# A change to a kernel

A Trainium2 kernel in raw Bass. Each change is traced through the code before it is run; then its result is given, and at the end why.

## The inputs

From the reference program:

~~~python
D_MODEL = 1024
BATCH = 1
SEQ = 512
DEPTH = 2
GRID_W = 64
CTX_LEN = 256
HEAD_DIM = 64
MIX_WIDTH = D_MODEL
ATT_WIDTH = MIX_WIDTH // 2
RET_WIDTH = MIX_WIDTH // 4
FOURIER_WIDTH = MIX_WIDTH - ATT_WIDTH - RET_WIDTH
ATT_Q_HEADS = ATT_WIDTH // HEAD_DIM
ATT_KV_HEADS = ATT_Q_HEADS // 4
ATT_GROUP = ATT_Q_HEADS // ATT_KV_HEADS
KV_WIDTH = ATT_KV_HEADS * HEAD_DIM
WINDOW = 128
BLOCK = 128
RET_HEADS = RET_WIDTH // HEAD_DIM
RET_CHUNK = 128
FOURIER_GROUPS = 4
FOURIER_DIM = FOURIER_WIDTH // FOURIER_GROUPS
PROJ_SIZES = (ATT_WIDTH, KV_WIDTH, KV_WIDTH, RET_WIDTH, RET_WIDTH, RET_WIDTH, RET_WIDTH, RET_WIDTH, FOURIER_WIDTH)
PROJ_WIDTH = ATT_WIDTH + 2 * KV_WIDTH + 5 * RET_WIDTH + FOURIER_WIDTH
D_FF = 4 * D_MODEL
N_MOD = 6
ROPE_BASE = 10000.0
EPS = 1e-6
NEG_INF = -1e30
kernel_name = 'hybrid_parallel_heads_dit_block'
_drawn_inputs = setup_inputs
def setup_inputs(seed: int = 0) -> dict:
    key = jax.random.key(seed)
    ks = jax.random.split(key, 20)
    f32 = jnp.float32
    def nrm(k, shape, scale):
        return jax.random.normal(k, shape, f32) * scale
    base_logit = jnp.asarray(np.log(2.0 ** (5 + np.arange(RET_HEADS)) - 1.0), f32)
    return {
        'x': nrm(ks[0], (BATCH, SEQ, D_MODEL), 1.0),
        'c': nrm(ks[1], (BATCH, D_MODEL), 1.0),
        'ctx': nrm(ks[2], (BATCH, CTX_LEN, D_MODEL), 1.0),
        'c_ctx': nrm(ks[3], (D_MODEL,), 1.0),
        'w_mod': nrm(ks[4], (DEPTH, D_MODEL, N_MOD * D_MODEL), 0.5 * D_MODEL ** -0.5),
        'b_mod': nrm(ks[5], (DEPTH, N_MOD * D_MODEL), 0.01),
        'norm1_g': 1.0 + nrm(ks[6], (DEPTH, D_MODEL), 0.01),
        'norm2_g': 1.0 + nrm(ks[7], (DEPTH, D_MODEL), 0.01),
        'w_in': nrm(ks[8], (DEPTH, D_MODEL, PROJ_WIDTH), D_MODEL ** -0.5),
        'w_out': nrm(ks[9], (DEPTH, MIX_WIDTH, D_MODEL), MIX_WIDTH ** -0.5),
        'q_norm_g': 1.0 + nrm(ks[10], (DEPTH, HEAD_DIM), 0.01),
        'k_norm_g': 1.0 + nrm(ks[11], (DEPTH, HEAD_DIM), 0.01),
        'attn_sink': nrm(ks[12], (DEPTH, ATT_Q_HEADS), 0.5),
        'ret_decay_logit': base_logit[None, None, :] + nrm(ks[13], (DEPTH, 2, RET_HEADS), 0.1),
        'ret_gn_g': 1.0 + nrm(ks[14], (DEPTH, RET_WIDTH), 0.01),
        'fourier_w': nrm(ks[15], (DEPTH, FOURIER_GROUPS, FOURIER_DIM, FOURIER_DIM), FOURIER_DIM ** -0.5),
        'w_ff1': nrm(ks[16], (DEPTH, D_MODEL, D_FF), D_MODEL ** -0.5),
        'w_ff2': nrm(ks[17], (DEPTH, D_FF, D_MODEL), D_FF ** -0.5),
    }
def setup_inputs(seed=0):
    import zlib
    import numpy as np
    out = dict(_drawn_inputs(seed))
    spreads = {}
    factors = {'norm1_g': 8.0,
     'norm2_g': 8.0,
     'q_norm_g': 8.0,
     'k_norm_g': 8.0,
     'attn_sink': 8.0,
     'ret_gn_g': 8.0}
    for name, (base, spread) in spreads.items():
        noise = np.random.default_rng([zlib.crc32(name.encode()), seed]).standard_normal(out[name].shape)
        drawn = base * np.exp(spread * noise) if base else spread * noise
        out[name] = jnp.asarray(drawn.astype(out[name].dtype))
    for name, factor in factors.items():
        out[name] = (out[name] * factor).astype(out[name].dtype)
    return out
~~~

## The kernel

This version passes the check below. Parts that the changes do not touch are left out, as marked.

~~~python
import concourse.bass as bass
from concourse import mybir
from contextlib import ExitStack
P = 128
D, DEPTH, LAT, CTX = 1024, 2, 512, 256
KT = D // P
NT, NL = (LAT + CTX) // P, LAT // P
COLS = LAT + CTX
HD = 64
PROJ = 2304
GROUPS = [(0, 512), (512, 512), (1024, 512), (1536, 512), (2048, 256)]
DFF = 4096
CHUNK = 4
NCHUNK = DFF // P // CHUNK
UE = 1024
UP, UO, UF = 18, 8, 64
UL = UP + UO + UF
NMOD = 48
MCH = 512
NST = 5
EPS = 1e-6
T_ID, T_MPREV, T_MNEXT, T_BLOCK, T_ROPE = 0, 128, 256, 384, 512
T_TMP = T_ROPE + NL * 256
TMP_DPOS, TMP_DNEG, TMP_MPOS, TMP_MNEG, TMP_C, TMP_S, TMP_IDX = 0, 128, 256, 384, 512, 640, 768
TMP_W = 772
TABLE = T_TMP + TMP_W
def proj_tiles(layer):
    out = []
    for g, (_, n) in enumerate(GROUPS):
        for t in range(NT):
            if layer == DEPTH - 1 and t >= NL and g in (0, 3, 4):
                continue
            out.append((g, t, 256 if (layer == DEPTH - 1 and t >= NL and g == 1) else n))
    return out
def build(nc, a):
    fp32, f32r, bf16 = mybir.dt.float32, mybir.dt.float32r, mybir.dt.bfloat16
    ALU, ACT, AX = mybir.AluOpType, mybir.ActivationFunctionType, mybir.AxisListType.X
    stack = ExitStack()
    def sb(name, shape, dt=fp32):
        return stack.enter_context(nc.sbuf_tensor(name, shape, dt))
    def overlay(*plans):
        got = []
        for n, plan in enumerate(plans):
            inner = ExitStack()
            target = stack if n == len(plans) - 1 else inner
            got.append([target.enter_context(nc.sbuf_tensor(*p)) for p in plan])
            inner.close()
        return got
    X = sb("X", [P, KT, COLS])
    (rs,), (Ahi, Alo) = overlay(
        [("ret_scratch", [P, 6, 512], fp32)],
        [("Ahi", [P, KT, COLS], f32r), ("Alo", [P, KT, COLS], f32r)])
    (Xin, rows, maskf, modst), (Zs, Zc), (SD,), (Pb, PTs, AO, _, PThi, PTlo, qbhi, qblo, khi, klo, vhi, vlo), (Hhi, Hlo, tmpt), (Pq, Pk, Pr, Pg, Pu) = overlay(
        [("Xin", [P, NT, D], fp32), ("rows", [P, 2, P], fp32), ("maskf", [P, 2, P], fp32),
         ("modst", [P, NST, UE], fp32)],
        [("Zs", [P, 2, 2, LAT], fp32), ("Zc", [P, 2, 2, CTX], fp32)],
        [("SD", [P, 2, NT, 2, P], fp32)],
        [("Pb", [P, 2, 640], fp32), ("PTs", [P, 2, 640], fp32), ("AO", [P, 512], fp32), ("skip_Pk", [P, NT, 512], fp32),
         ("PThi", [P, 2, 640], f32r), ("PTlo", [P, 2, 640], f32r), ("qbhi", [P, 2, 4, P], f32r), ("qblo", [P, 2, 4, P], f32r),
         ("khi", [P, COLS], f32r), ("klo", [P, COLS], f32r), ("vhi", [P, NT, P], f32r), ("vlo", [P, NT, P], f32r)],
        [("Hhi", [P, 2, CHUNK, COLS], f32r), ("Hlo", [P, 2, CHUNK, COLS], f32r), ("tmpt", [P, 1536], fp32)],
        [("Pq", [P, NT, 512], fp32), ("Pk", [P, NT, 512], fp32), ("Pr", [P, NT, 512], fp32),
         ("Pg", [P, NT, 512], fp32), ("Pu", [P, NT, 256], fp32)])
    PG = [Pq, Pk, Pr, Pg, Pu]
    (Rt, Tb, Ab, sqb, macc), (outs,), (_, _, scr), (qT, kT, rqT, rkT) = overlay(
        [("Rt", [P, COLS], fp32), ("Tb", [P, 2, COLS], fp32), ("Ab", [P, 2, COLS], fp32), ("sqb", [P, 2, COLS], fp32),
         ("macc", [P, 2, 512], fp32)],
        [("outs", [P, NL, D], fp32)],
        [("skip_q", [P, 4, COLS], fp32), ("skip_k", [P, COLS], fp32), ("scr", [P, 3, 512], fp32)],
        [("qT", [P, 4, COLS], fp32), ("kT", [P, COLS], fp32), ("rqT", [P, 2, COLS], fp32), ("rkT", [P, 2, COLS], fp32)])
# ... lines 71 to 76 left out
    identb = sb("identb", [P, P], bf16)
    maskb = sb("maskb", [P, 2, P], bf16)
# ... lines 79 to 82 left out
    WCS = sb("WCS", [P, 2, 2, P])
# ... lines 84 to 94 left out
    XI = sb("XI", [P, 2, 4])
    ZE = sb("ZE", [P, 2, 4])
    CDa = sb("CDa", [P, 8])
    CD = sb("CD", [P, 2, 2])
# ... lines 99 to 103 left out
    den = sb("den", [P, 2, 8])
    esi = sb("esi", [P, 8])
    es = sb("es", [P, 8])
    gst = sb("gst", [P, 4, 8])
    epst = sb("epst", [P, 1])
    def pb(name, n):
        return stack.enter_context(nc.psum_tensor(name, [P, n], fp32))
    psA, psB, psS = pb("psA", 1024), pb("psB", 1024), pb("psS", 1024)
    pair = [psA, psB]
    ps6, ps7 = pb("ps6", 512), pb("ps7", 512)
    tokbank = [psA[:, 0:512], psA[:, 512:1024], psB[:, 0:512], psB[:, 512:1024], psS[:, 0:512], psS[:, 512:1024]]
    names = """consts_in x_in tmp_in stored rows_T par_ready csil_ready mod_used mod_step modp_ready mod_red mod_evac xT_ready x_ready
        stat_sq stat_used rt_sqrt dve a_full a_hi a_ready hi_done lo_done unit_done proj_ready p_ready qk_var qk_sqrt
        q_ready k_ready rq_ready rk_ready tr_ready tr_evac za_evac zb_evac zc_evac y_ready y_hi y_lo
        kz_ready kv_ready st_ready sc_ready md_ready ret_ready g_cent g_sq g_var g_sqrt ro_ready rT_ready rT_hi rT_lo
        kq_hi kq_lo qb_hi qb_lo s_ready s_max s_exp pt_ready pt_evac pt_hi pt_lo pv_ready es_in es_out ao_ready aoT_ready aoT_hi aoT_lo
        lin_ready relu_done h_full h_hi h_lo resid_done prep_lg prep_e prep_act prep_w prep_wd out_T out_a out_d
        act pool_init mask_ready""".split()
    S = {n: stack.enter_context(nc.semaphore(n)) for n in names}
    raw_in = [stack.enter_context(nc.semaphore(f"raw_in{i}")) for i in range(2)]
    mod_in = [stack.enter_context(nc.semaphore(f"mod_in{i}")) for i in range(2)]
    modst_in = [stack.enter_context(nc.semaphore(f"modst_in{i}")) for i in range(NST)]
    evac_index, n = {}, 0
    for l in range(DEPTH):
        for g, t, _ in proj_tiles(l):
            n += 2 if g == 2 else 1
            evac_index[l, g, t] = n
    TT = [NT, NL]
    CW = [COLS, LAT]
    SPLITS = [[(0, 512), (512, 256)], [(0, 512)]]
    MOD1 = 53
    DFT_FIRST = [48, 101]
    HPOS = [0, 2, 1, 3]
    LT = UO + 32 + 64
# ... lines 138 to 140 left out
    TR_FIRST = [0, len(trs[0])]
    WALK = [[4, 5, 0, 1, 2, 3], [5, 4, 3, 2, 1, 0]]
    ITEMS = []
# ... lines 144 to 147 left out
    ITEM_FIRST = [0, 8 * TT[0]]
    def band(b):
        if b >= NL:
            return [], None, None
        ks = list(range(max(0, b - 1), min(NL, b + 2)))
        return ks, (0 if b > 0 else None), (len(ks) - 1 if b < NL - 1 else None)
# ... lines 154 to 167 left out
    def proj_signal(l, g, t):
        here = [tt for gg, tt, _ in proj_tiles(l) if gg == g]
        if t == here[-1]:
            return "unit_done", UP * l + (4 * g + 4 if g < 4 else UP)
        n = sum(len(proj_tiles(x)) - len(GROUPS) for x in range(l))
        for gg in range(g):
            n += sum(1 for x, _, _ in proj_tiles(l) if x == gg) - 1
        return "proj_ready", n + here.index(t) + 1
# ... lines 176 to 178 left out
        def w_load(u, slot, dst, src, first):
            if not first:
                sp.wait_ge(S["lo_done"], u - 1)
            sp.dma_start(dst, src).then_inc(raw_in[slot], 16)
        def m_load(w, slot, dst, src):
            sp.wait_ge(S["mod_used"], w - 1)
            sp.dma_start(dst, src).then_inc(mod_in[slot], 16)
# ... lines 186 to 189 left out
        def mod_src(l, chunk, part):
            return a["w_mod"][l].rearrange("(k p) n -> p k n", p=P)[:, 2 * part:2 * part + 2, bass.ds(chunk * MCH, MCH)]
        def proj_src(l, u):
            g, part = u // 4, u % 4
            c0, n = GROUPS[g]
            k = 2 if n == 512 else 4
            v = a["w_in"][l].rearrange("(k p) n -> p k n", p=P)
            return v[:, part * k:(part + 1) * k, c0:c0 + n]
        def ff1_src(l, f):
            return a["w_ff1"][l].rearrange("(k p) n -> p k n", p=P)[:, :, bass.ds(f * P, P)]
        def ff2_src(l, c, o):
            return a["w_ff2"][l].rearrange("(k p) n -> p k n", p=P)[:, bass.ds(c * CHUNK, CHUNK), o * 256:(o + 1) * 256]
        def tmp_load(l):
            sp.dma_start(tmpt[:, 0:TMP_W], a["table"][:, T_TMP:TABLE]).then_inc(S["tmp_in"], 16)
            for pp in range(2):
                sp.dma_start(fw[:, pp, :], a["fourier_w"][l, 2 * pp:2 * pp + 2].rearrange("g c d -> (g c) d"))\
                    .then_inc(S["tmp_in"], 16)
# ... lines 207 to 213 left out
        def first_mod(w):
            if w >= NST:
                sp.wait_ge(S["mod_used"], w - NST + 1)
            sp.dma_start(modst[:, w % NST, :].rearrange("p (k n) -> p k n", k=2), mod_src(0, w // 4, w % 4)).then_inc(modst_in[w % NST], 16)
# ... lines 218 to 256 left out
            def half(c, mod):
                for k in range(8):
                    u = uf + 4 + c * 8 + k
                    slot = (uf + k) % 2
                    if k < 4:
                        w_load(u, slot, r8(slot), ff1_src(l, (c + 1) * 4 + k), False)
                    else:
                        w_load(u, slot, r4(slot), ff2_src(l, c, k - 4), False)
                    if mod:
                        slot = (MOD1 + k) % 2
                        m_load(MOD1 + c * 8 + k, slot, m2(slot), mod_src(1, c * 2 + k // 4, k % 4))
# ... lines 268 to 280 left out
    def _(pool):
        nc.gpsimd.memset(WCS[:, :, :, :], 0.0).then_inc(S["pool_init"], 1)
        nc.gpsimd.memset(ones[:, :], 1.0 / D).then_inc(S["pool_init"], 1)
        nc.gpsimd.memset(epst[:, :], EPS).then_inc(S["pool_init"], 1)
        def low_parts(u0, u1):
            with pool.Fori(u0 // 2, u1 // 2) as i:
                for s in range(2):
                    pool.wait_ge(S["hi_done"], i * 2 + s + 1)
                    nc.gpsimd.tensor_tensor(Wlo[:, s, :], raw[:, s, :], Whi[:, s, :], ALU.subtract).then_inc(S["lo_done"], 1)
        low_parts(0, UP + 2)
        for l in range(DEPTH):
            for n in range(8 * TT[l]):
                it = ITEM_FIRST[l] + n
                w = (len(band(ITEMS[it][1])[0]) + 2) * P
                pool.wait_ge(S["pt_hi"], it + 1)
                nc.gpsimd.tensor_tensor(PTlo[:, it % 2, 0:w], PTs[:, it % 2, 0:w], PThi[:, it % 2, 0:w], ALU.subtract).then_inc(S["pt_lo"], 1)
            low_parts(l * UL + UP + 2, min((l + 1) * UL + UP + 2, DEPTH * UL))
    @blk.scalar
    def _(act):
        def hi(slot, round_, sem, value):
            act.wait_ge(raw_in[slot], round_ * 16 + 16)
            if sem is not None:
                act.wait_ge(S[sem], value)
            nc.scalar.activation(Whi[:, slot, :], raw[:, slot, :], ACT.Copy).then_inc(S["hi_done"], 1)
        def hi_static(u):
            if u < DEPTH * UL:
                sem, value = unit_through(u - 2) if u >= 2 else (None, 0)
                hi(u % 2, u // 2, sem, value)
        act_count = [0]
        def link(ins):
            ins.then_inc(S["act"], 1)
            act_count[0] += 1
            act.wait_ge(S["act"], act_count[0])
        def stat_squares(n, m, cols, ready, value):
            s = 8 * n + m
            act.wait_ge(ready, value)
            if s >= 2:
                act.wait_ge(S["stat_used"], s - 1)
            nc.scalar.activation(sqb[:, m % 2, 0:cols], X[:, m, 0:cols], ACT.Square).then_inc(S["stat_sq"], 1)
        def norm(n, cols):
            act.wait_ge(S["stat_used"], 8 * n + 8)
            nc.scalar.activation(Rt[:, 0:cols], psS[:, 0:cols], ACT.Sqrt, bias=epst[:, 0:1]).then_inc(S["rt_sqrt"], 1)
            for k in range(KT):
                act.wait_ge(S["a_full"], 8 * n + k + 1)
                nc.scalar.activation(Ahi[:, k, 0:cols], Ab[:, k % 2, 0:cols], ACT.Copy).then_inc(S["a_hi"], 1)
        def prep(l):
            act.wait_ge(S["prep_lg"], 2 * l + 1)
# ... lines 328 to 332 left out
            for d in range(2):
# ... lines 334 to 337 left out
                i = TMP_IDX + 2 * d
                nc.scalar.activation(XI[:, d, :], lg[:, 4 * d:4 * d + 4], ACT.Exp, scale=tmpt[:, i:i + 1]).then_inc(S["prep_act"], 1)
                nc.scalar.activation(ZE[:, d, :], lg[:, 4 * d:4 * d + 4], ACT.Exp, scale=tmpt[:, i + 1:i + 2]).then_inc(S["prep_act"], 1)
            nc.scalar.activation(CDa[:, :], lg, ACT.Exp, scale=128.0).then_inc(S["prep_act"], 1)
# ... lines 342 to 352 left out
        for l in range(DEPTH):
# ... lines 354 to 357 left out
            for u in range(UP):
                last_of_group = (u % 4 == 3) if u < 16 else (u == 17)
                if last_of_group:
# ... lines 361 to 363 left out
                    for j, (gg, t, w) in enumerate(tiles):
# ... lines 365 to 372 left out
                        if g == 2:
                            nc.scalar.activation(dst[:, 0:256], src[:, 0:256], ACT.Copy, scale=HD ** -0.5).then_inc(S["p_ready"], 1)
                            nc.scalar.activation(dst[:, 256:512], src[:, 256:512], ACT.Copy).then_inc(S["p_ready"], 1)
                        else:
                            nc.scalar.activation(dst, src, ACT.Silu if g == 3 else ACT.Copy).then_inc(S["p_ready"], 1)
                hi_static(u0 + u + 2)
                if u == 9:
                    act.wait_ge(S["qk_var"], l + 1)
                    nc.scalar.activation(srt[:, :, :], ssq[:, :, :], ACT.Sqrt).then_inc(S["qk_sqrt"], 1)
            for j, (kind, i) in enumerate(trs[l]):
# ... lines 383 to 388 left out
                else:
                    dst, src = (rqT if kind == "rq" else rkT)[:, i, 0:CW[l]], src[:, 0:CW[l]]
                nc.scalar.activation(dst, src, ACT.Copy).then_inc(S["tr_evac"], 1)
            act.wait_ge(S["mod_used"], DFT_FIRST[l] + NL)
            nc.scalar.activation(Zs[:, 0, :, :].rearrange("p a b -> p (a b)"), psA[:, :], ACT.Copy).then_inc(S["za_evac"], 1)
            if l == 0:
                act.wait_ge(S["mod_used"], DFT_FIRST[0] + NL + 1)
                nc.scalar.activation(Zc[:, :, :, :].rearrange("p a b c -> p (a b c)"), psS[:, :], ACT.Copy).then_inc(S["zc_evac"], 1)
            act.wait_ge(S["y_ready"], 2 * l + 1)
            nc.scalar.activation(Ahi[:, 6:8, 0:LAT], psA[:, :].rearrange("p (a b) -> p a b", a=2), ACT.Copy).then_inc(S["y_hi"], 1)
            if l == 0:
                act.wait_ge(S["y_ready"], 2)
                nc.scalar.activation(Ahi[:, 6:8, LAT:COLS], psB[:, 0:512].rearrange("p (a b) -> p a b", a=2), ACT.Copy).then_inc(S["y_hi"], 1)
            for j in range(TT[l]):
                r = l * NT + j
# ... lines 404 to 406 left out
                nc.scalar.activation(gst[:, 2, :], gst[:, 1, :], ACT.Sqrt).then_inc(S["g_sqrt"], 1)
                act.wait_ge(S["rT_ready"], r + 1)
                nc.scalar.activation(Ahi[:, 4:6, j * P:(j + 1) * P], ps7[:, 0:256].rearrange("p (a b) -> p a b", a=2), ACT.Copy).then_inc(S["rT_hi"], 1)
            nc.scalar.activation(khi[:, :], kT[:, :], ACT.Copy).then_inc(S["kq_hi"], 1)
            nc.scalar.activation(vhi[:, :, :], Pk[:, :, P:2 * P], ACT.Copy).then_inc(S["kq_hi"], 1)
            def query_hi(b):
                if b >= 2:
                    act.wait_ge(S["s_ready"], ITEM_FIRST[l] + 8 * (b - 1))
                nc.scalar.activation(qbhi[:, b % 2, :, :], qT[:, :, b * P:(b + 1) * P], ACT.Copy).then_inc(S["qb_hi"], 1)
            query_hi(0)
            n_items = 8 * TT[l]
            for s in range(n_items + 8):
                if s < n_items:
                    it = ITEM_FIRST[l] + s
                    _, b, h, k = ITEMS[it]
# ... lines 422 to 425 left out
                    q = b % 2
                    act.wait_ge(S["s_max"], it + 1)
                    if it >= 2:
                        act.wait_ge(S["pt_ready"], it - 1)
                    nc.scalar.activation(Pb[:, it % 2, 0:w], pair[it % 2][:, 0:w], ACT.Exp, bias=nm[:, q, h:h + 1],
                                         scale=HD ** -0.5, accum_out=den[:, q, h:h + 1]).then_inc(S["s_exp"], 1)
                    if k == 7:
                        act.wait_ge(S["es_in"], l * NT + b + 1)
                        nc.scalar.activation(es[:, :], esi[:, :], ACT.Exp).then_inc(S["es_out"], 1)
                if 2 <= s < n_items + 2:
                    it = ITEM_FIRST[l] + s - 2
                    w = (len(band(ITEMS[it][1])[0]) + 2) * P
                    act.wait_ge(S["pt_ready"], it + 1)
                    if it >= 2:
                        act.wait_ge(S["pt_lo"], it - 1)
                    nc.scalar.activation(PTs[:, it % 2, 0:w], psS[:, 0:w], ACT.Copy).then_inc(S["pt_evac"], 1)
                if s >= 15 and (s - 15) % 8 == 0 and (s - 15) // 8 < TT[l]:
                    b = (s - 15) // 8
                    act.wait_ge(S["aoT_ready"], l * NT + b + 1)
                    nc.scalar.activation(Ahi[:, 0:4, b * P:(b + 1) * P], ps7[:, :].rearrange("p (a b) -> p a b", a=4), ACT.Copy).then_inc(S["aoT_hi"], 1)
            for u in range(UO):
                hi_static(u0 + UP + u + 2)
# ... lines 448 to 451 left out
            def relu(f, hpar, p, k, before):
                act.wait_ge(S["lin_ready"], before + 1)
                nc.scalar.activation(Tb[:, k % 2, 0:CW[l]], pair[p][:, 0:CW[l]], ACT.Relu).then_inc(S["relu_done"], 1)
                act.wait_ge(S["h_full"], f + 1)
                nc.scalar.activation(Hhi[:, hpar, k, 0:CW[l]], Ab[:, k % 2, 0:CW[l]], ACT.Copy).then_inc(S["h_hi"], 1)
            lin0 = 104 * l + 8
            for k in range(4):
                hi_static(uf + k + 2)
                relu(32 * l + k, 0, k % 2, k, lin0 + k)
            def half(c, par):
                for k in range(8):
                    hi((uf + k) % 2, (uf + 6 + k) // 2 + c * 4, "lin_ready",
                       lin0 + 4 + c * 12 + (k + 1 if k < 4 else 4 + 2 * (k - 3)))
                    if k < 4:
                        relu(32 * l + 4 + c * 4 + k, 1 - par, k % 2, k, lin0 + 4 + c * 12 + k)
# ... lines 467 to 475 left out
        for t in (0, 2):
            act.wait_ge(S["out_T"], t + 1)
            nc.scalar.activation(outs[:, t, :], pair[0][:, :], ACT.Copy).then_inc(S["out_a"], 1)
    @blk.vector
    def _(dve):
        V = nc.vector
        counts = {}
        def link(ins, sem="dve"):
            counts[sem] = counts.get(sem, 0) + 1
            ins.then_inc(S[sem], 1)
            dve.wait_ge(S[sem], counts[sem])
        def bc(ap, axis, shape):
            return ap.unsqueeze(axis).to_broadcast(shape)
# ... lines 489 to 506 left out
        def mod_reduce(l, chunk, g):
            dve.wait_ge(S["modp_ready"], g + 1)
            for s, ps in ((0, ps6), (1, ps7)):
                V.tensor_reduce(modT[:, l, bass.ds(chunk * 4, 4), s], ps[:, :].rearrange("p (t k) -> p t k", t=4),
                                axis=AX, op=ALU.add).then_inc(S["mod_red"], 1)
            dve.wait_ge(S["mod_red"], g * 2 + 2)
            V.tensor_tensor(modT[:, l, bass.ds(chunk * 4, 4), :], modT[:, l, bass.ds(chunk * 4, 4), :],
                            bc(bmodT[:, l, bass.ds(chunk * 4, 4)], 2, [P, 4, 2]), ALU.add).then_inc(S["mod_evac"], 1)
        def gain(l, k):
            g = parT[:, 16 * k + 8 * l:16 * k + 8 * l + 8]
            link(V.scalar_tensor_tensor(out=gs[:, l, k, :, :], in0=modT[:, l, 24 * k + 8:24 * k + 16, :], scalar=1.0,
                                        in1=bc(g, 2, [P, 8, 2]), op0=ALU.add, op1=ALU.mult))
# ... lines 519 to 522 left out
            def low(j):
                dve.wait_ge(S["a_hi"], 8 * n + j + 1)
                V.tensor_tensor(Alo[:, j, 0:cols], Ab[:, j % 2, 0:cols], Ahi[:, j, 0:cols], ALU.subtract).then_inc(S["a_ready"], 1)
# ... lines 526 to 581 left out
        def resid(l, chunk, m, p, value):
            dve.wait_ge(S["lin_ready"], value)
            w = CW[l]
            if w > LAT:
                V.scalar_tensor_tensor(out=X[:, m, LAT:w], in0=pair[p][:, LAT:w], scalar=modT[:, l, 8 * chunk + m, 1:2],
                                       in1=X[:, m, LAT:w], op0=ALU.mult, op1=ALU.add)
            V.scalar_tensor_tensor(out=X[:, m, 0:LAT], in0=pair[p][:, 0:LAT], scalar=modT[:, l, 8 * chunk + m, 0:1],
                                   in1=X[:, m, 0:LAT], op0=ALU.mult, op1=ALU.add).then_inc(S["resid_done"], 1)
        y_n = 0
        for l in range(DEPTH):
            norm(l, 0, COLS)
            prep(l)
            def rotate(v, nh, C, Sn, r, out_sem):
                n, i = nh * HD, HD // (2 * r)
                v3 = v.rearrange("p (h d) -> p h d", h=nh)
                link(V.tensor_tensor(scr[:, 1, 0:n].rearrange("p (h d) -> p h d", h=nh), v3, bc(C, 1, [P, nh, HD]), ALU.mult))
                vs = v.rearrange("p (h r f i) -> p h r f i", h=nh, r=r, f=2)
                os = scr[:, 2, 0:n].rearrange("p (h r f i) -> p h r f i", h=nh, r=r, f=2)
                ss = Sn.rearrange("p (r f i) -> p r f i", r=r, f=2)
                for f in range(2):
                    for q in range(r):
                        link(V.tensor_tensor(os[:, :, q, f, :], vs[:, :, q, 1 - f, :], bc(ss[:, q, f, :], 1, [P, nh, i]), ALU.mult))
                link(V.tensor_tensor(v, scr[:, 1, 0:n], scr[:, 2, 0:n], ALU.add), out_sem)
            def q_squares(t):
                if t < TT[l]:
                    dve.wait_ge(S["p_ready"], evac_index[l, 0, t])
                    link(V.tensor_tensor(scr[:, 0, :], Pq[:, t, :], Pq[:, t, :], ALU.mult))
                    link(V.reduce_sum(ssq[:, t, 0:8], scr[:, 0, :].rearrange("p (h d) -> p h d", h=8), axis=AX))
                else:
                    link(V.memset(ssq[:, t, 0:8], 1.0))
            def k_squares():
                for t in range(NT):
                    dve.wait_ge(S["p_ready"], evac_index[l, 1, t])
                    link(V.tensor_tensor(scr[:, 0, 0:P], Pk[:, t, 0:P], Pk[:, t, 0:P], ALU.mult))
                    link(V.reduce_sum(ssq[:, t, 8:10], scr[:, 0, 0:P].rearrange("p (h d) -> p h d", h=2), axis=AX))
                link(V.tensor_scalar(ssq[:, :, :], ssq[:, :, :], 1.0 / HD, EPS, ALU.mult, ALU.add), "qk_var")
            def qk_roots():
                dve.wait_ge(S["qk_sqrt"], l + 1)
                link(V.reciprocal(srt[:, :, :], srt[:, :, :]))
            def qk(t):
                for v, nh, c0, i, sem in ((Pq[:, t, :], 8, 0, 0, "q_ready"), (Pk[:, t, 0:P], 2, 8, 1, "k_ready")):
                    if i == 0 and t >= TT[l]:
                        continue
                    v3 = v.rearrange("p (h d) -> p h d", h=nh)
                    link(V.tensor_tensor(v3, v3, bc(srt[:, t, c0:c0 + nh], 2, [P, nh, HD]), ALU.mult))
                    if t < NL:
                        rotate(v, nh, ropeg[:, t, 2 * i, :], ropeg[:, t, 2 * i + 1, :], 2, sem)
                    else:
                        link(V.tensor_tensor(v3, v3, bc(qkg[:, l, i, :], 1, [P, nh, HD]), ALU.mult), sem)
            def rq(t):
                rotate(Pk[:, t, 256:512], 4, rope[:, t, 2, :], rope[:, t, 3, :], 1, "rq_ready")
            def rk(t):
                dve.wait_ge(S["p_ready"], evac_index[l, 2, t])
                rotate(Pr[:, t, 0:256], 4, rope[:, t, 2, :], rope[:, t, 3, :], 1, "rk_ready")
# ... lines 636 to 678 left out
            for t in range(TT[l]):
# ... lines 680 to 703 left out
                dve.wait_ge(S["rT_hi"], r + 1)
                V.tensor_tensor(Alo[:, 4:6, t * P:(t + 1) * P], ps7[:, 0:256].rearrange("p (a b) -> p a b", a=2),
                                Ahi[:, 4:6, t * P:(t + 1) * P], ALU.subtract).then_inc(S["rT_lo"], 1)
            dve.wait_ge(S["kq_hi"], 2 * l + 1)
            V.tensor_tensor(klo[:, :], kT[:, :], khi[:, :], ALU.subtract).then_inc(S["kq_lo"], 1)
            dve.wait_ge(S["kq_hi"], 2 * l + 2)
            V.tensor_tensor(vlo[:, :, :], Pk[:, :, P:2 * P], vhi[:, :, :], ALU.subtract).then_inc(S["kq_lo"], 1)
            def query_lo(b):
                dve.wait_ge(S["qb_hi"], l * NT + b + 1)
                V.tensor_tensor(qblo[:, b % 2, :, :], qT[:, :, b * P:(b + 1) * P], qbhi[:, b % 2, :, :], ALU.subtract).then_inc(S["qb_lo"], 1)
            query_lo(0)
            n_items = 8 * TT[l]
            for s in range(n_items + 8):
                if s < n_items:
                    it = ITEM_FIRST[l] + s
                    _, b, h, k = ITEMS[it]
                    w = (len(band(b)[0]) + 2) * P
                    dve.wait_ge(S["s_ready"], it + 1)
                    link(V.reduce_max(mx[:, it % 2:it % 2 + 1], pair[it % 2][:, 0:w], axis=AX))
                    link(V.tensor_scalar(nm[:, b % 2, h:h + 1], mx[:, it % 2:it % 2 + 1], -HD ** -0.5, nsink[:, l, h:h + 1],
                                         ALU.mult, ALU.min), "s_max")
                    if k == 7:
                        if l * NT + b >= 1:
                            dve.wait_ge(S["es_out"], l * NT + b)
                        link(V.tensor_tensor(esi[:, :], nm[:, b % 2, :], sinkb[:, l, :], ALU.add), "es_in")
                    if k == 2 and b + 1 < TT[l]:
                        query_lo(b + 1)
                if s >= 12 and (s - 12) % 8 == 0 and (s - 12) // 8 < TT[l]:
                    b = (s - 12) // 8
                    dve.wait_ge(S["es_out"], l * NT + b + 1)
                    link(V.tensor_tensor(es[:, :], es[:, :], den[:, b % 2, :], ALU.add))
                    link(V.reciprocal(es[:, :], es[:, :]))
                    dve.wait_ge(S["pv_ready"], ITEM_FIRST[l] + 8 * b + 8)
                    V.tensor_tensor(AO[:, :].rearrange("p (h d) -> p h d", h=8), ps6[:, :].rearrange("p (h d) -> p h d", h=8),
                                    bc(es[:, :], 2, [P, 8, HD]), ALU.mult).then_inc(S["ao_ready"], 1)
                if 3 <= s < n_items + 3:
                    it = ITEM_FIRST[l] + s - 3
                    w = (len(band(ITEMS[it][1])[0]) + 2) * P
                    dve.wait_ge(S["pt_evac"], it + 1)
                    if it >= 2:
                        dve.wait_ge(S["pv_ready"], it - 1)
                    V.tensor_copy(PThi[:, it % 2, 0:w], PTs[:, it % 2, 0:w]).then_inc(S["pt_hi"], 1)
                if s >= 15 and (s - 15) % 8 == 0 and (s - 15) // 8 < TT[l]:
                    b = (s - 15) // 8
                    dve.wait_ge(S["aoT_hi"], l * NT + b + 1)
                    V.tensor_tensor(Alo[:, 0:4, b * P:(b + 1) * P], ps7[:, :].rearrange("p (a b) -> p a b", a=4),
                                    Ahi[:, 0:4, b * P:(b + 1) * P], ALU.subtract).then_inc(S["aoT_lo"], 1)
            for m in range(KT):
                resid(l, 2, m, m % 2, 104 * l + m + 1)
            norm(l, 1, CW[l])
            w = CW[l]
            def hidden(f, hpar, k):
                dve.wait_ge(S["relu_done"], f + 1)
                V.tensor_tensor(Ab[:, k % 2, 0:w], Tb[:, k % 2, 0:w], Tb[:, k % 2, 0:w], ALU.mult).then_inc(S["h_full"], 1)
                dve.wait_ge(S["h_hi"], f + 1)
                V.tensor_tensor(Hlo[:, hpar, k, 0:w], Ab[:, k % 2, 0:w], Hhi[:, hpar, k, 0:w], ALU.subtract).then_inc(S["h_lo"], 1)
            lin0 = 104 * l + 8
            for k in range(4):
                hidden(32 * l + k, 0, k)
            def half(c, par, mod):
                def m(*ks):
                    for k in ks:
                        if mod:
                            w = c * 8 + MOD1 + k
                            dve.wait_ge(mod_in[(MOD1 + k) % 2], c * 64 + 16 * ((MOD1 + k - 16) // 2 + 1))
                            mod_unit(w, c * 8 + NMOD + k, k % 4, modraw[:, (MOD1 + k) % 2, :], macc)
                def r(*ms):
                    for i in ms:
                        resid(l, 5, i, i % 2, lin0 + 4 + c * 12 + 4 + i + 1)
# ... lines 773 to 800 left out
    def _(pe):
        mm = nc.tensor.matmul
        def tr(out, in_, n=P):
            return nc.tensor.transpose(out, in_, ident[0:n, 0:n])
        def mod_sums(w, wd, acc):
            pe.wait_ge(S["mod_used"], w + 1)
            pe.wait_ge(S["mod_step"], wd * 3 + 3)
            for s, ps in ((0, ps6), (1, ps7)):
                for t in range(4):
                    last = tr(ps[:, t * P:(t + 1) * P], acc[:, s, t * P:(t + 1) * P])
            last.then_inc(S["modp_ready"], 1)
        def stats(n, m, splits):
            pe.wait_ge(S["stat_sq"], 8 * n + m + 1)
            for c0, w in splits:
                last = mm(psS[:, c0:c0 + w], ones[:, :], sqb[:, m % 2, c0:c0 + w], start=(m == 0), stop=(m == KT - 1))
            last.then_inc(S["stat_used"], 1)
        def fourier_weights(l):
            pe.wait_ge(S["tmp_in"], 48 * (l + 1))
            for s in range(2):
                for q in range(2):
                    last = mm(ps7[:, (2 * s + q) * HD:(2 * s + q + 1) * HD], tmpt[:, TMP_C + s * P:TMP_C + (s + 1) * P], fw[:, q, :], start=True, stop=True)
            last.then_inc(S["prep_w"], 1)
# ... lines 823 to 843 left out
        for l in range(DEPTH):
# ... lines 845 to 948 left out
            for t in range(TT[l]):
# ... lines 950 to 973 left out
                last.then_inc(S["rT_ready"], 1)
            pe.wait_ge(S["rT_lo"], l * NT + TT[l])
            pe.wait_ge(S["y_lo"], 2 * l + (2 if l == 0 else 1))
            pe.wait_ge(S["kq_lo"], 2 * l + 2)
            n_items = 8 * TT[l]
            for s in range(n_items + 8):
                if s < n_items:
                    it = ITEM_FIRST[l] + s
                    _, b, h, k = ITEMS[it]
                    ks, mprev, mnext = band(b)
                    nb = len(ks)
                    q = slice(64 * (h // 4), 64 * (h // 4) + 64)
                    qh, ql = qbhi[q, b % 2, h % 4, :], qblo[q, b % 2, h % 4, :]
                    if k == 0:
                        pe.wait_ge(S["qb_lo"], l * NT + b + 1)
                    dst = pair[it % 2]
                    if s >= 2:
                        pe.wait_ge(S["s_exp"], it - 1)
                    def scores(c0, k0, n, more):
                        mm(dst[:, c0:c0 + n], qh, khi[q, k0:k0 + n], start=True, stop=False)
                        mm(dst[:, c0:c0 + n], ql, khi[q, k0:k0 + n], start=False, stop=False)
                        return mm(dst[:, c0:c0 + n], qh, klo[q, k0:k0 + n], start=False, stop=not more)
                    if nb:
                        scores(0, ks[0] * P, nb * P, True)
                        for i, mt in ((0, mprev), (1, mnext)):
                            if mt is not None:
                                mm(dst[:, mt * P:(mt + 1) * P], identb[:, :], maskb[:, i, :], start=False, stop=(i == 1 or mnext is None))
                    if nb == 3:
                        scores(nb * P, LAT, P, False)
                        last = scores((nb + 1) * P, LAT + P, P, False)
                    else:
                        last = scores(nb * P, LAT, 2 * P, False)
                    last.then_inc(S["s_ready"], 1)
                if 2 <= s < n_items + 2:
                    it = ITEM_FIRST[l] + s - 2
                    nk = len(band(ITEMS[it][1])[0]) + 2
                    pe.wait_ge(S["s_exp"], it + 1)
                    if s >= 3:
                        pe.wait_ge(S["pt_evac"], it)
                    for i in range(nk):
                        last = tr(psS[:, i * P:(i + 1) * P], Pb[:, it % 2, i * P:(i + 1) * P])
                    last.then_inc(S["pt_ready"], 1)
                if 4 <= s < n_items + 4:
                    it = ITEM_FIRST[l] + s - 4
                    _, b, h, k = ITEMS[it]
                    keys = band(b)[0] + [NL, NL + 1]
                    pe.wait_ge(S["pt_lo"], it + 1)
                    if k == 0 and b > 0:
                        pe.wait_ge(S["ao_ready"], l * NT + b)
                    for i, kt in enumerate(keys):
                        out = ps6[:, h * HD:(h + 1) * HD]
                        ph, pl = PThi[:, it % 2, i * P:(i + 1) * P], PTlo[:, it % 2, i * P:(i + 1) * P]
                        vc = slice((h // 4) * HD, (h // 4 + 1) * HD)
                        mm(out, ph, vhi[:, kt, vc], start=(i == 0), stop=False)
                        mm(out, ph, vlo[:, kt, vc], start=False, stop=False)
                        last = mm(out, pl, vhi[:, kt, vc], start=False, stop=(i == len(keys) - 1))
                    last.then_inc(S["pv_ready"], 1)
                if s >= 14 and (s - 14) % 8 == 0 and (s - 14) // 8 < TT[l]:
                    b = (s - 14) // 8
                    pe.wait_ge(S["ao_ready"], l * NT + b + 1)
                    if b >= 1:
                        pe.wait_ge(S["aoT_lo"], l * NT + b)
                    for q in range(4):
                        last = tr(ps7[:, q * P:(q + 1) * P], AO[:, q * P:(q + 1) * P])
                    last.then_inc(S["aoT_ready"], 1)
            pe.wait_ge(S["aoT_lo"], l * NT + TT[l])
            def tile(dst, slot, offs, hi_, lo_, w, waits=None):
                for i, off in enumerate(offs):
                    if waits is not None:
                        waits(i)
                    wh, wl = Whi[:, slot, off:off + P], Wlo[:, slot, off:off + P]
                    first, fin = i == 0, i == len(offs) - 1
                    for wt, x, f, e in ((wh, hi_, first, False), (wh, lo_, False, False), (wl, hi_, False, fin)):
                        for c0, cn in SPLITS[l]:
                            last = mm(dst[:, c0:c0 + cn], wt, x[:, i, c0:c0 + cn], start=f, stop=e)
                return last
# ... lines 1050 to 1060 left out
            def a_wait(n):
                return lambda k: pe.wait_ge(S["a_ready"], 8 * n + k + 1)
            for k in range(4):
                uu = uf + k
                pe.wait_ge(S["lo_done"], uu + 1)
                if k >= 2:
                    pe.wait_ge(S["relu_done"], 32 * l + k - 1)
                tile(pair[k % 2], uu % 2, k8, Ahi, Alo, CW[l], a_wait(2 * l + 1) if k == 0 else None).then_inc(S["lin_ready"], 1)
            def ff2(c, par, k, uu, slot):
                pe.wait_ge(S["lo_done"], uu + 1)
# ... lines 1071 to 1137 left out
    def cs(pos, half):
        fr = (f(10000.0) ** (-np.arange(half, dtype=f) / f(half))).astype(f)
        ang = (pos.astype(f)[:, None] * fr[None, :]).astype(f).astype(np.float64)
        return np.cos(ang), np.sin(ang)
# ... lines 1142 to 1159 left out
    def dft(n):
        w = 2 * np.pi * (np.outer(np.arange(n), np.arange(n)) % n) / n
        return (np.stack([np.cos(w), np.sin(w)]) / np.sqrt(n * HD)).astype(f)
# ... lines 1163 to 1165 left out
_INS = ["x", "c", "ctx", "c_ctx", "w_mod", "b_mod", "norm1_g", "norm2_g", "w_in", "w_out", "q_norm_g", "k_norm_g",
        "attn_sink", "ret_decay_logit", "ret_gn_g", "fourier_w", "w_ff1", "w_ff2"]
def kernel(**inputs):
# ... lines 1169 to 1175 left out
    for name in _INS + list(consts):
        v = _np.ascontiguousarray(consts[name] if name in consts else inputs[name])
        arrays[f"in_{name}_dram"] = v
        args[name] = nc.dram_tensor(f"in_{name}_dram", v.shape, _mybir.dt.from_np(v.dtype), kind="ExternalInput").ap()
    args["out"] = nc.dram_tensor("out_0_dram", (1, LAT, D), _mybir.dt.float32, kind="ExternalOutput").ap()
# ... lines 1181 to 1184 left out
~~~

## The check

Each version is built for the chip and then run in the instruction-level simulator with its race detector on. The run must end, and the outputs must be finite and agree with the reference within bounds. A version can fail by a data race, a semaphore race, a deadlock, NaN or inf, wrong values, a read of memory that it has not written, or a refusal by the build. The simulator fills memory that was never written with NaN and refuses most reads of bytes that still belong to an earlier tile. The race detector takes semaphore waits and drains, with what follows from them, as order. Queue order serves between TensorE's matmuls and transposes, except in the row-tile case below; on another engine it does not order a compute instruction's write after an earlier compute instruction's read, whatever the distance. It also counts as data races, when nothing orders them, two engines on one PSUM bank and 32-partition quadrant, reads included; two matmuls from different row tiles of one tiling mode into one bank and quadrant; and two Pool instructions in which different Q7 cores both read or both write the same 16 partitions, the cores being counted from each operand's start partition. A wait on an engine's compute instruction covers its earlier compute instructions. Most reads of SBUF or PSUM bytes last written under another tensor's name are refused, padding included.

## Change 1, to the kernel above

~~~diff
--- before.py
+++ after.py
@@ -50,14 +50,13 @@
     (rs,), (Ahi, Alo) = overlay(
         [("ret_scratch", [P, 6, 512], fp32)],
         [("Ahi", [P, KT, COLS], f32r), ("Alo", [P, KT, COLS], f32r)])
-    (Xin, rows, maskf, modst), (Zs, Zc), (SD,), (Pb, PTs, AO, _, PThi, PTlo, qbhi, qblo, khi, klo, vhi, vlo), (Hhi, Hlo, tmpt), (Pq, Pk, Pr, Pg, Pu) = overlay(
+    (Xin, rows, maskf, modst), (Zs, Zc), (SD,), (Pb, PTs, AO, _, qs, kh, kl), (Hhi, Hlo, tmpt), (Pq, Pk, Pr, Pg, Pu) = overlay(
         [("Xin", [P, NT, D], fp32), ("rows", [P, 2, P], fp32), ("maskf", [P, 2, P], fp32),
          ("modst", [P, NST, UE], fp32)],
         [("Zs", [P, 2, 2, LAT], fp32), ("Zc", [P, 2, 2, CTX], fp32)],
         [("SD", [P, 2, NT, 2, P], fp32)],
         [("Pb", [P, 2, 640], fp32), ("PTs", [P, 2, 640], fp32), ("AO", [P, 512], fp32), ("skip_Pk", [P, NT, 512], fp32),
-         ("PThi", [P, 2, 640], f32r), ("PTlo", [P, 2, 640], f32r), ("qbhi", [P, 2, 4, P], f32r), ("qblo", [P, 2, 4, P], f32r),
-         ("khi", [P, COLS], f32r), ("klo", [P, COLS], f32r), ("vhi", [P, NT, P], f32r), ("vlo", [P, NT, P], f32r)],
+         ("qs", [P, 2, 2, 4, P], f32r), ("kh", [P, 2, COLS], f32r), ("kl", [P, 2, COLS], f32r)],
         [("Hhi", [P, 2, CHUNK, COLS], f32r), ("Hlo", [P, 2, CHUNK, COLS], f32r), ("tmpt", [P, 1536], fp32)],
         [("Pq", [P, NT, 512], fp32), ("Pk", [P, NT, 512], fp32), ("Pr", [P, NT, 512], fp32),
          ("Pg", [P, NT, 512], fp32), ("Pu", [P, NT, 256], fp32)])
@@ -116,7 +115,7 @@
         stat_sq stat_used rt_sqrt dve a_full a_hi a_ready hi_done lo_done unit_done proj_ready p_ready qk_var qk_sqrt
         q_ready k_ready rq_ready rk_ready tr_ready tr_evac za_evac zb_evac zc_evac y_ready y_hi y_lo
         kz_ready kv_ready st_ready sc_ready md_ready ret_ready g_cent g_sq g_var g_sqrt ro_ready rT_ready rT_hi rT_lo
-        kq_hi kq_lo qb_hi qb_lo s_ready s_max s_exp pt_ready pt_evac pt_hi pt_lo pv_ready es_in es_out ao_ready aoT_ready aoT_hi aoT_lo
+        kq_hi kq_lo qb_hi qb_lo s_ready s_max s_exp pt_ready pt_evac pv_ready es_in es_out ao_ready aoT_ready aoT_hi aoT_lo
         lin_ready relu_done h_full h_hi h_lo resid_done prep_lg prep_e prep_act prep_w prep_wd out_T out_a out_d
         act pool_init mask_ready""".split()
     S = {n: stack.enter_context(nc.semaphore(n)) for n in names}
@@ -289,11 +288,6 @@
                     nc.gpsimd.tensor_tensor(Wlo[:, s, :], raw[:, s, :], Whi[:, s, :], ALU.subtract).then_inc(S["lo_done"], 1)
         low_parts(0, UP + 2)
         for l in range(DEPTH):
-            for n in range(8 * TT[l]):
-                it = ITEM_FIRST[l] + n
-                w = (len(band(ITEMS[it][1])[0]) + 2) * P
-                pool.wait_ge(S["pt_hi"], it + 1)
-                nc.gpsimd.tensor_tensor(PTlo[:, it % 2, 0:w], PTs[:, it % 2, 0:w], PThi[:, it % 2, 0:w], ALU.subtract).then_inc(S["pt_lo"], 1)
             low_parts(l * UL + UP + 2, min((l + 1) * UL + UP + 2, DEPTH * UL))
     @blk.scalar
     def _(act):
@@ -407,12 +401,15 @@
                 nc.scalar.activation(gst[:, 2, :], gst[:, 1, :], ACT.Sqrt).then_inc(S["g_sqrt"], 1)
                 act.wait_ge(S["rT_ready"], r + 1)
                 nc.scalar.activation(Ahi[:, 4:6, j * P:(j + 1) * P], ps7[:, 0:256].rearrange("p (a b) -> p a b", a=2), ACT.Copy).then_inc(S["rT_hi"], 1)
-            nc.scalar.activation(khi[:, :], kT[:, :], ACT.Copy).then_inc(S["kq_hi"], 1)
-            nc.scalar.activation(vhi[:, :, :], Pk[:, :, P:2 * P], ACT.Copy).then_inc(S["kq_hi"], 1)
+            for g in range(2):
+                for half_ in range(2):
+                    nc.scalar.activation(kh[64 * half_:64 * half_ + 64, g, :], kT[64 * g:64 * g + 64, :], ACT.Copy).then_inc(S["kq_hi"], 1)
             def query_hi(b):
                 if b >= 2:
                     act.wait_ge(S["s_ready"], ITEM_FIRST[l] + 8 * (b - 1))
-                nc.scalar.activation(qbhi[:, b % 2, :, :], qT[:, :, b * P:(b + 1) * P], ACT.Copy).then_inc(S["qb_hi"], 1)
+                for g in range(2):
+                    q = slice(64 * g, 64 * g + 64)
+                    nc.scalar.activation(qs[q, b % 2, g, :, :], qT[q, :, b * P:(b + 1) * P], ACT.Copy).then_inc(S["qb_hi"], 1)
             query_hi(0)
             n_items = 8 * TT[l]
             for s in range(n_items + 8):
@@ -437,7 +434,7 @@
                     w = (len(band(ITEMS[it][1])[0]) + 2) * P
                     act.wait_ge(S["pt_ready"], it + 1)
                     if it >= 2:
-                        act.wait_ge(S["pt_lo"], it - 1)
+                        act.wait_ge(S["pv_ready"], it - 1)
                     nc.scalar.activation(PTs[:, it % 2, 0:w], psS[:, 0:w], ACT.Copy).then_inc(S["pt_evac"], 1)
                 if s >= 15 and (s - 15) % 8 == 0 and (s - 15) // 8 < TT[l]:
                     b = (s - 15) // 8
@@ -704,13 +701,16 @@
                 dve.wait_ge(S["rT_hi"], r + 1)
                 V.tensor_tensor(Alo[:, 4:6, t * P:(t + 1) * P], ps7[:, 0:256].rearrange("p (a b) -> p a b", a=2),
                                 Ahi[:, 4:6, t * P:(t + 1) * P], ALU.subtract).then_inc(S["rT_lo"], 1)
-            dve.wait_ge(S["kq_hi"], 2 * l + 1)
-            V.tensor_tensor(klo[:, :], kT[:, :], khi[:, :], ALU.subtract).then_inc(S["kq_lo"], 1)
-            dve.wait_ge(S["kq_hi"], 2 * l + 2)
-            V.tensor_tensor(vlo[:, :, :], Pk[:, :, P:2 * P], vhi[:, :, :], ALU.subtract).then_inc(S["kq_lo"], 1)
+            for g in range(2):
+                dve.wait_ge(S["kq_hi"], 4 * l + 2 * g + 2)
+                q = slice(64 * g, 64 * g + 64)
+                for half_ in range(2):
+                    V.tensor_tensor(kl[64 * half_:64 * half_ + 64, g, :], kT[q, :], kh[q, g, :], ALU.subtract).then_inc(S["kq_lo"], 1)
             def query_lo(b):
-                dve.wait_ge(S["qb_hi"], l * NT + b + 1)
-                V.tensor_tensor(qblo[:, b % 2, :, :], qT[:, :, b * P:(b + 1) * P], qbhi[:, b % 2, :, :], ALU.subtract).then_inc(S["qb_lo"], 1)
+                for g in range(2):
+                    dve.wait_ge(S["qb_hi"], 2 * (l * NT + b) + g + 1)
+                    q, across = slice(64 * g, 64 * g + 64), slice(64 - 64 * g, 128 - 64 * g)
+                    V.tensor_tensor(qs[across, b % 2, g, :, :], qT[q, :, b * P:(b + 1) * P], qs[q, b % 2, g, :, :], ALU.subtract).then_inc(S["qb_lo"], 1)
             query_lo(0)
             n_items = 8 * TT[l]
             for s in range(n_items + 8):
@@ -736,13 +736,6 @@
                     dve.wait_ge(S["pv_ready"], ITEM_FIRST[l] + 8 * b + 8)
                     V.tensor_tensor(AO[:, :].rearrange("p (h d) -> p h d", h=8), ps6[:, :].rearrange("p (h d) -> p h d", h=8),
                                     bc(es[:, :], 2, [P, 8, HD]), ALU.mult).then_inc(S["ao_ready"], 1)
-                if 3 <= s < n_items + 3:
-                    it = ITEM_FIRST[l] + s - 3
-                    w = (len(band(ITEMS[it][1])[0]) + 2) * P
-                    dve.wait_ge(S["pt_evac"], it + 1)
-                    if it >= 2:
-                        dve.wait_ge(S["pv_ready"], it - 1)
-                    V.tensor_copy(PThi[:, it % 2, 0:w], PTs[:, it % 2, 0:w]).then_inc(S["pt_hi"], 1)
                 if s >= 15 and (s - 15) % 8 == 0 and (s - 15) // 8 < TT[l]:
                     b = (s - 15) // 8
                     dve.wait_ge(S["aoT_hi"], l * NT + b + 1)
@@ -974,7 +967,7 @@
                 last.then_inc(S["rT_ready"], 1)
             pe.wait_ge(S["rT_lo"], l * NT + TT[l])
             pe.wait_ge(S["y_lo"], 2 * l + (2 if l == 0 else 1))
-            pe.wait_ge(S["kq_lo"], 2 * l + 2)
+            pe.wait_ge(S["kq_lo"], 4 * l + 4)
             n_items = 8 * TT[l]
             for s in range(n_items + 8):
                 if s < n_items:
@@ -982,27 +975,24 @@
                     _, b, h, k = ITEMS[it]
                     ks, mprev, mnext = band(b)
                     nb = len(ks)
-                    q = slice(64 * (h // 4), 64 * (h // 4) + 64)
-                    qh, ql = qbhi[q, b % 2, h % 4, :], qblo[q, b % 2, h % 4, :]
+                    g = h // 4
+                    q = qs[:, b % 2, g, h % 4, :]
                     if k == 0:
-                        pe.wait_ge(S["qb_lo"], l * NT + b + 1)
+                        pe.wait_ge(S["qb_lo"], 2 * (l * NT + b) + 2)
                     dst = pair[it % 2]
                     if s >= 2:
                         pe.wait_ge(S["s_exp"], it - 1)
-                    def scores(c0, k0, n, more):
-                        mm(dst[:, c0:c0 + n], qh, khi[q, k0:k0 + n], start=True, stop=False)
-                        mm(dst[:, c0:c0 + n], ql, khi[q, k0:k0 + n], start=False, stop=False)
-                        return mm(dst[:, c0:c0 + n], qh, klo[q, k0:k0 + n], start=False, stop=not more)
+                    pieces = [(0, LAT, 2 * P)]
                     if nb:
-                        scores(0, ks[0] * P, nb * P, True)
+                        pieces.append((2 * P, ks[0] * P, 2 * P))
+                    if nb == 3:
+                        pieces.append((4 * P, ks[2] * P, P))
+                    for c0, k0, n in pieces:
+                        mm(dst[:, c0:c0 + n], q, kh[:, g, k0:k0 + n], start=True, stop=False)
                         for i, mt in ((0, mprev), (1, mnext)):
-                            if mt is not None:
-                                mm(dst[:, mt * P:(mt + 1) * P], identb[:, :], maskb[:, i, :], start=False, stop=(i == 1 or mnext is None))
-                    if nb == 3:
-                        scores(nb * P, LAT, P, False)
-                        last = scores((nb + 1) * P, LAT + P, P, False)
-                    else:
-                        last = scores(nb * P, LAT, 2 * P, False)
+                            if mt is not None and c0 <= (2 + mt) * P < c0 + n:
+                                mm(dst[:, (2 + mt) * P:(3 + mt) * P], identb[:, :], maskb[:, i, :], start=False, stop=False)
+                        last = mm(dst[:, c0:c0 + n], q, kl[:, g, k0:k0 + n], start=False, stop=True)
                     last.then_inc(S["s_ready"], 1)
                 if 2 <= s < n_items + 2:
                     it = ITEM_FIRST[l] + s - 2
@@ -1013,20 +1003,16 @@
                     for i in range(nk):
                         last = tr(psS[:, i * P:(i + 1) * P], Pb[:, it % 2, i * P:(i + 1) * P])
                     last.then_inc(S["pt_ready"], 1)
-                if 4 <= s < n_items + 4:
-                    it = ITEM_FIRST[l] + s - 4
+                if 3 <= s < n_items + 3:
+                    it = ITEM_FIRST[l] + s - 3
                     _, b, h, k = ITEMS[it]
-                    keys = band(b)[0] + [NL, NL + 1]
-                    pe.wait_ge(S["pt_lo"], it + 1)
+                    keys = [NL, NL + 1] + band(b)[0]
+                    pe.wait_ge(S["pt_evac"], it + 1)
                     if k == 0 and b > 0:
                         pe.wait_ge(S["ao_ready"], l * NT + b)
                     for i, kt in enumerate(keys):
-                        out = ps6[:, h * HD:(h + 1) * HD]
-                        ph, pl = PThi[:, it % 2, i * P:(i + 1) * P], PTlo[:, it % 2, i * P:(i + 1) * P]
-                        vc = slice((h // 4) * HD, (h // 4 + 1) * HD)
-                        mm(out, ph, vhi[:, kt, vc], start=(i == 0), stop=False)
-                        mm(out, ph, vlo[:, kt, vc], start=False, stop=False)
-                        last = mm(out, pl, vhi[:, kt, vc], start=False, stop=(i == len(keys) - 1))
+                        last = mm(ps6[:, h * HD:(h + 1) * HD], PTs[:, it % 2, i * P:(i + 1) * P],
+                                  Pk[:, kt, P + (h // 4) * HD:P + (h // 4 + 1) * HD], start=(i == 0), stop=(i == len(keys) - 1))
                     last.then_inc(S["pv_ready"], 1)
                 if s >= 14 and (s - 14) % 8 == 0 and (s - 14) // 8 < TT[l]:
                     b = (s - 14) // 8
~~~

### Trace

1. Hunks in order.
 - Overlay: `PThi, PTlo, qbhi, qblo, khi, klo, vhi, vlo` go; `qs [P,2,2,4,P]`, `kh [P,2,COLS]` and `kl [P,2,COLS]` come, all f32r.
 - Names: `pt_hi`, `pt_lo` removed.
 - Pool: the per-item low-part loop removed.
 - ACT: four `kh` copies (`kq_hi` +4 per layer), two `qs` copies per block (`qb_hi` +2).
 - ACT: the PTs evacuation waits on `pv_ready` instead of `pt_lo`.
 - DVE: four `kl` subtracts, two `qs` low subtracts per block; the `PThi` copy removed.
 - PE: `kq_lo` target 4l+4; scores stacked on 128 rows, context keys first.
 - PE: PV moves from item s-4 to item s-3, one fp32 matmul per key tile, reading `PTs` and `Pk`.

2. Space. Per partition Pb 5120 + PTs 5120 + AO 2048 = 12288, exactly Pq. `skip_Pk` 12288 lies exactly on Pk. Then qs is 2*2*4*128*4 = 8192 (24576 to 32768), kh 6144 (to 38912), kl 6144 (to 45056). The largest plan is 55296, so nothing grows. The new tensors lie over Pr and Pg, leaving Pk intact. The ACT writes come after `rT_ready` of the last tile; the transposes it signals follow the retention work on that tile. Part of that stretch is left out. The removed qbhi occupied 34816 to 38912, across the same Pr/Pg boundary, and was also first written by ACT at this point.

3. Does the stacking give the right product? For g=0, `qs[0:64]` gets the high part from ACT and `across` = 64:128 gets the low part. For g=1, 64:128 is high and `across` = 0:64 is low. `kh[64*half_:64*half_+64, g, :]` holds the group's keys in both halves, and so does `kl`. So q against kh gives (qh+ql)kh, and against kl gives (qh+ql)kl. All 128 rows are written before the read. The DVE inputs `kT[q]` and `kh[q, g]` share start partition 64g, as do `qT[q]` and `qs[q]`; the Trainium skill's hang condition on two SBUF inputs in different quadrants does not apply.

4. Counts. `kq_hi` reaches 4 in layer 0 and 8 in layer 1; DVE waits 2, 4, then 6, 8. `kq_lo` is 4 then 8, against `4 * l + 4`. `qb_hi` for block b, half g: 2(l*6+b)+g+1, so 1, 2 for b=0; 11, 12 for b=5; 13, 14 for layer 1's b=0. PE waits `qb_lo` at 2(l*6+b)+2. All agree. Reuse of a `qs` slot at b=2: ACT waits `s_ready` at ITEM_FIRST+8, so block 0's score reads are done, and DVE's write follows through `qb_hi`.

5. Score pieces. b=0 has ks=[0,1]: pieces at columns 0 and 256, `mnext`=1 at column 384, inside the second. b=1 has three tiles: an added piece at 512, `mprev` at 256 and `mnext` at 512. b=3: `mprev` at 256. b=4, 5: only columns 0:256. Piece 1's `start=True` clears bits of the bank shared with piece 0. By the Trainium skill's PSUM page this clears bits and not data; piece 0 has already had both its matmuls, and piece 1 opens only then. No partial sum is lost. PV's `keys = [NL, NL + 1] + band(b)[0]` matches that column order.

6. PTs reuse. ACT writes slot it%2 after `pv_ready` reaches it-1, so PV of item it-2 has finished reading. PE reads after `pt_evac` it+1. Pk's v columns are written under the name Pk, and `skip_Pk` is never written. Both PV operands are fp32. This closes.

7. Where does moving PV a step earlier meet its other wait? PV of item 8b now runs on PE at s = 8b+3, and still has `if k == 0 and b > 0: pe.wait_ge(S["ao_ready"], l * NT + b)`. For b=1 in layer 0 that is item 8 at PE step 11, waiting `ao_ready` 1. ITEMS itself is left out, but `ITEM_FIRST[l] + 8 * b + 8` for a finished block and the `k == 0` and `k == 7` uses give eight consecutive items per block.

8. Who raises `ao_ready`? DVE, under the unchanged `if s >= 12 and (s - 12) % 8 == 0`, so at DVE step 12 for block 0. Before that branch, in the same step, DVE executes the `s < n_items` part: it = 12 and `dve.wait_ge(S["s_ready"], it + 1)`, that is 13. n_items is 48, so this part is active.

9. PE order. At step 11 PE issues scores of item 11 (`s_ready` 12), transposes of item 9, then PV of item 8, which stops at `ao_ready` 1. Scores of item 12, the only source of `s_ready` 13, belong to PE step 12, behind that wait. DVE waits at step 12 for `s_ready` 13, and its `ao_ready` increment is behind that wait. The two wait on each other. Could DVE reach the increment otherwise? Its other needs, `es_out` 1 and `pv_ready` 8, are met (PV of item 7 is at PE step 10), yet they stand after the blocked line.

10. The before version for comparison of positions: PV of item 8 was at PE step 12, where item 12's scores had already been issued earlier in the same step, so `s_ready` 13 arrived first. The shift to s-3 removes exactly that one step of slack.

11. Does PE get as far as step 11? At step 3, PV of item 0 waits `pt_evac` 1. ACT evacuates item 0 at its step 2, after Exp of item 2, whose scores PE issued at step 2. At step 10, PV of item 7 needs `pt_evac` 8, from ACT step 9; Exp of item 9 has its scores from PE step 9. ACT's wait for item 7 is `pv_ready` 6, PV of item 5, PE step 8. All satisfied.

12. Weighing. Layout, stacked operands, counts, masks and PTs reuse close. The cycle between PE's `ao_ready` wait at step 11 and DVE's `s_ready` wait at step 12 holds on every schedule, since it rests on each engine's own program order. No earlier fault was found. The forecast is a deadlock in layer 0's attention at the first block change.

Verdict before the run: it deadlocks (chance of passing: 3 in 100).

### Result

The version deadlocked.

~~~text
DeadlockException: Deadlock detected!
simulate(): machine quiescent with 43 timeline(s) still parked — deadlock:
  core 0 I-1020: parked on SemWait { wait: SyncWait { sync_type: semaphore, id: 159, ant_name: Some("s_max"), wait_mode: sem_ge_imm, wait_value: Some(13), wait_reg: None }, receive_overhead_ns: 4 }
  core 0 I-219: parked on SemWait { wait: SyncWait { sync_type: semaphore, id: 122, ant_name: Some("lo_done"), wait_mode: sem_ge_imm, wait_value: Some(21), wait_reg: None }, receive_overhead_ns: 0 }
  core 0 I-3648: parked on SemWait { wait: SyncWait { sync_type: semaphore, id: 158, ant_name: Some("s_ready"), wait_mode: sem_ge_imm, wait_value: Some(13), wait_reg: None }, receive_overhead_ns: 7 }
  core 0 I-647: parked on SemWait { wait: SyncWait { sync_type: semaphore, id: 121, ant_name: Some("hi_done"), wait_mode: sem_ge_reg, wait_value: None, wait_reg: Some("Pool_tmp_644") }, receive_overhead_ns: 35 }
  core 0 I-7235: parked on SemWait { wait: SyncWait { sync_type: semaphore, id: 166, ant_name: Some("ao_ready"), wait_mode: sem_ge_imm, wait_value: Some(1), wait_reg: None }, receive_overhead_ns: 29 }
[cut]
~~~

## Trying a fix

Steps 7 to 9 found it: `ao_ready` 1 is PE's wait, `s_ready` 13 DVE's, and `s_max` 13 is ACT's, following from them. A repair must raise `ao_ready` before DVE waits for item 12; moving the AO branch to step 11 keeps PV's shift.

~~~diff
--- before.py
+++ after.py
@@ -729,6 +729,6 @@
                     if k == 2 and b + 1 < TT[l]:
                         query_lo(b + 1)
-                if s >= 12 and (s - 12) % 8 == 0 and (s - 12) // 8 < TT[l]:
-                    b = (s - 12) // 8
+                if s >= 11 and (s - 11) % 8 == 0 and (s - 11) // 8 < TT[l]:
+                    b = (s - 11) // 8
                     dve.wait_ge(S["es_out"], l * NT + b + 1)
                     link(V.tensor_tensor(es[:, :], es[:, :], den[:, b % 2, :], ALU.add))
~~~

At DVE step 11 the wait is `s_ready` 12, whose scores PE issues before blocking; `pv_ready` 8 comes from PE step 10 and `es_out` 1 from ACT step 7. The last block's branch, at step 51 or 35, stays inside the loop. AO's next write follows `aoT_hi`. Counts and space are unchanged. What remains is a data or naming fault in the new layout that the deadlock hid, which the traced waits make unlikely. Chance of passing: 88 in 100.

The patched version passed the check.

The run confirms that the patch cures the deadlock; the stacked layout passed with it, and the chip was not run. In the tries, "A repair must raise `ao_ready` before DVE waits for item 12" is too strong: PE issuing item 12's scores before its `ao_ready` wait would also break the cycle. PV's shift is kept; DVE's row maximum for item 12 now stands behind block 0's normalisation.

## Why change 1 failed

The deciding rule comes from the code: each engine's waits run in program order, so an increment that stands behind a wait cannot help to satisfy what that wait needs. The Trainium skill's page on hangs names an unsatisfiable set of semaphore waits as a cause, so a chip would hang too; not run.

The trace in hindsight. The forecast was right. Steps 8 and 9 decided it. Step 10 gives the right protection in the earlier kernel, and step 11's chain recounts correctly: PV of item 7 at PE step 10 needs `pt_evac` 8, and ACT's evacuation needs `pv_ready` 6.

Step 2 rested partly on left-out retention lines, and step 7 inferred the order of `ITEMS`; the parked `ao_ready` wait bears out the latter for the first block change. The step numbers of the try rest on the same inferred order, and step 11 and the try pass over left-out lines of ACT's item loop.

The patched version leaves the stacked layout, the counts, the piece order and the `PTs` reuse of steps 2 to 6 untouched, and it passed, so the checker found no fault in them.

To carry over. When a pipeline stage is moved on one engine, lay its remaining waits beside the place at which the other engine raises each semaphore. Then check what that engine waits for ahead of that place, and whether the first engine supplies it only behind its own wait.
